# A change to a kernel

A Trainium2 kernel in Tile for eight cores. Each change is traced through the code before it is run; then its result is given, and at the end why.

## The inputs

From the reference program:

~~~python
D_MODEL = 1024
BATCH = 1
SEQ = 2048
DEPTH = 1
D_MIX = D_MODEL
D_CONV = D_MIX // 2
CONV_HEADS = 8
CONV_WIDTH = 3
D_POOL = D_MIX - D_CONV
POOL_WINDOWS = (2, 4, 8, 16)
N_POOL_GROUPS = len(POOL_WINDOWS)
D_POOL_GROUP = D_POOL // N_POOL_GROUPS
D_IN_PROJ = 3 * D_CONV + D_POOL
N_EXPERT_GROUPS = 4
EXPERTS_PER_GROUP = 8
N_EXPERTS = N_EXPERT_GROUPS * EXPERTS_PER_GROUP
TOP_K = 2
D_EXPERT = D_MODEL // 2
EXPERT_BLOCK = 128
D_PLE = 256
DEEPNORM_ALPHA = (2 * DEPTH) ** 0.25
DEEPNORM_BETA = (8 * DEPTH) ** -0.25
LN_EPS = 1e-5
kernel_name = "hybrid_conv_pool_hmoe_encoder"
_drawn_inputs = setup_float32
def setup_float32(seed: int = 0) -> dict:
    key = jax.random.key(0)
    ks = jax.random.split(key, 32)
    L, D = DEPTH, D_MODEL
    def nrm(k, shape, scale):
        return jax.random.normal(k, shape, jnp.float32) * scale
    return {
        "x": nrm(ks[0], (BATCH, SEQ, D), 1.0),
        "p": nrm(ks[1], (DEPTH, BATCH, SEQ, D_PLE), 1.0),
        "ln0_g": 1.0 + nrm(ks[2], (D,), 0.02),
        "ln0_b": nrm(ks[3], (D,), 0.02),
        "w_in": nrm(ks[4], (L, D, D_IN_PROJ), D ** -0.5),
        "b_in": nrm(ks[5], (L, D_IN_PROJ), 0.02),
        "conv_w": nrm(ks[6], (L, CONV_WIDTH, D_CONV), CONV_WIDTH ** -0.5),
        "pool_w": nrm(ks[7], (L, N_POOL_GROUPS, D_POOL_GROUP, D_POOL_GROUP), D_POOL_GROUP ** -0.5),
        "pool_scale": 1.0 + nrm(ks[8], (L, D_POOL), 0.02),
        "w_o": nrm(ks[9], (L, D_MIX, D), DEEPNORM_BETA * D_MIX ** -0.5),
        "ln1_g": 1.0 + nrm(ks[10], (L, D), 0.02),
        "ln1_b": nrm(ks[11], (L, D), 0.02),
        "w_router_group": nrm(ks[12], (L, D, N_EXPERT_GROUPS), D ** -0.5),
        "b_router_group": nrm(ks[13], (L, N_EXPERT_GROUPS), 0.01),
        "w_router_expert": nrm(ks[14], (L, N_EXPERT_GROUPS, D, EXPERTS_PER_GROUP), D ** -0.5),
        "b_router_expert": nrm(ks[15], (L, N_EXPERT_GROUPS, EXPERTS_PER_GROUP), 0.01),
        "w1": nrm(ks[16], (L, N_EXPERTS, D, D_EXPERT), D ** -0.5),
        "w3": nrm(ks[17], (L, N_EXPERTS, D, D_EXPERT), D ** -0.5),
        "w2": nrm(ks[18], (L, N_EXPERTS, D_EXPERT, D), DEEPNORM_BETA * D_EXPERT ** -0.5),
        "w_ple_gate": nrm(ks[19], (L, D, D), D ** -0.5),
        "b_ple_gate": nrm(ks[20], (L, D), 0.02),
        "w_ple_proj": nrm(ks[21], (L, D_PLE, D), DEEPNORM_BETA * D_PLE ** -0.5),
        "ln2_g": 1.0 + nrm(ks[22], (L, D), 0.02),
        "ln2_b": nrm(ks[23], (L, D), 0.02),
    }
def setup_float32(seed=0):
    import zlib
    import numpy as np
    out = dict(_drawn_inputs(seed))
    spreads = {}
    factors = {'b_in': 14.907,
     'pool_scale': 16.711,
     'b_router_group': 26.774,
     'b_router_expert': 21.541,
     'b_ple_gate': 29.364,
     'ln2_g': 22.755,
     'ln2_b': 23.357,
     'ln0_b': 4.147}
    for name, (base, spread) in spreads.items():
        noise = np.random.default_rng([zlib.crc32(name.encode()), seed]).standard_normal(out[name].shape)
        drawn = base * np.exp(spread * noise) if base else spread * noise
        out[name] = __import__('jax').numpy.asarray(drawn.astype(out[name].dtype))
    for name, factor in factors.items():
        out[name] = (out[name] * factor).astype(out[name].dtype)
    return out
def setup_inputs():
    return {k: jnp.asarray(v).astype(jnp.bfloat16) for k, v in setup_float32(0).items()}
~~~

## The kernel

This version passes the check below.

~~~python
import numpy as np
import concourse.bass as bass
import concourse.tile as tile
from concourse import mybir
from concourse.kernels.custom_comms.mesh import tile_mesh_allgather_device, tile_mesh_alltoall_device
F32 = mybir.dt.float32
BF = mybir.dt.bfloat16
I32 = mybir.dt.int32
U32 = mybir.dt.uint32
F16 = mybir.dt.float16
OP = mybir.AluOpType
ACT = mybir.ActivationFunctionType
AX = mybir.AxisListType
ALPHA = float(2 ** 0.25)
EPS = 1e-5
RG = [list(range(8))]
WINDOWS = (2, 4, 8, 16)
def input_shard_spec():
    return {"p": (None, None, ("core_a", "core_b", "hbm"), None)}
def _tables():
    t = np.arange(128)
    cols = {}
    parts = []
    off = 0
    def put(name, a):
        nonlocal off
        a = np.asarray(a, np.float32)
        parts.append(a)
        cols[name] = (off, off + a.shape[1])
        off += a.shape[1]
    put("ident", np.eye(128))
    put("ltri", (t[:, None] < t[None, :]).astype(np.float32))
    put("iota", np.broadcast_to(np.arange(128), (128, 128)))
    put("vals", t[:, None] + np.arange(8)[None, :] * 128 + 1)
    put("rmask", np.broadcast_to((np.arange(32) % 8 != 0), (128, 32)))
    sel = np.zeros((8, 32, 4), np.float32)
    for c in range(8):
        for g in range(4):
            sel[c, g * 8 + c, g] = 1.0
    core = np.zeros((8, 4 * 16 + 2), np.float32)
    for c in range(8):
        pos = c * 256 + np.concatenate([np.arange(8), np.arange(248, 256)])
        for g, w in enumerate(WINDOWS):
            left = w // 2
            right = w - 1 - left
            cnt = np.minimum(pos + right + 1, 2048) - np.maximum(pos - left, 0)
            core[c, 0:32].reshape(4, 8)[g] = (w / cnt.astype(np.float32))[:8]
            core[c, 32:64].reshape(4, 8)[g] = (w / cnt.astype(np.float32))[8:]
        core[c, 64] = 0.0 if c == 0 else 1.0
        core[c, 65] = 0.0 if c == 7 else 1.0
    return np.concatenate(parts, axis=1).astype(np.float32), cols, core, sel
def kernel(tc, ins, outs):
    nc = tc.nc
    V, S, G, T = nc.vector, nc.scalar, nc.gpsimd, nc.tensor
    out = outs[0]
    pid = nc.partition_id()
    tab, cols, core, sel = _tables()
    tab_d = nc.inline_tensor(tab, name="tab")
    core_d = nc.inline_tensor(core, name="coretab")
    sel_d = nc.inline_tensor(sel, name="seltab")
    import contextlib
    es = contextlib.ExitStack()
    with es:
        cp = es.enter_context(tc.tile_pool(name="const", bufs=1))
        wp = es.enter_context(tc.tile_pool(name="wts", bufs=12))
        xr = es.enter_context(tc.tile_pool(name="xr", bufs=1))
        sb = es.enter_context(tc.tile_pool(name="sb", bufs=2))
        sm = es.enter_context(tc.tile_pool(name="small", bufs=2))
        dp = es.enter_context(tc.tile_pool(name="dram", bufs=1, space=bass.MemoryType.DRAM))
        pp = es.enter_context(tc.tile_pool(name="psum", bufs=6, space=bass.MemoryType.PSUM))
        pc = es.enter_context(tc.tile_pool(name="psumc", bufs=2, space=bass.MemoryType.PSUM))
        chain = ("fp_", "tp1", "lg", "mt", "mp", "rk", "ip", "tpp")
        def bank(shape, dt, name):
            return (pc if name in chain else pp).tile(shape, dt, name=name, tag="b")
        x = ins["x"]
        xt = [cp.tile([128, 1024], BF, name=f"x{h}", tag="xs", bufs=2) for h in range(2)]
        xh = sb.tile([128, 1024], BF, name="xh", tag="t2", bufs=3)
        ct = cp.tile([128, tab.shape[1]], F32, name="ct")
        x0d = nc.sync.dma_start(out=xt[0][:], in_=x[0, bass.ds(pid * 256, 128), :])
        nc.scalar.dma_start(out=xh[0:8, :], in_=x[0, bass.ds((pid * 256 + 2040) % 2048, 8), :])
        nc.scalar.dma_start(out=xh[8:16, :], in_=x[0, bass.ds((pid * 256 + 256) % 2048, 8), :])
        x1d = nc.sync.dma_start(out=xt[1][:], in_=x[0, bass.ds(pid * 256 + 128, 128), :])
        nc.sync.dma_start(out=ct[:], in_=tab_d[:, :])
        def C(name):
            a, b = cols[name]
            return ct[:, a:b]
        stg = cp.tile([48, 128], BF, name="stg")
        r0 = 0
        for src in (ins["ln0_g"][:], ins["ln0_b"][:], ins["b_in"][0, :], ins["pool_scale"][0, :]):
            n_ = src.shape[0] // 128
            (nc.sync if r0 < 16 else nc.scalar).dma_start(out=stg[r0:r0 + n_, :], in_=src.rearrange("(k p) -> k p", p=128))
            r0 += n_
        nc.scalar.dma_start(out=stg[36:48, :], in_=ins["conv_w"][0].rearrange("j (c p) -> (j c) p", p=128))
        fv = cp.tile([128, 48], F32, name="fv")
        g0T, b0T, binT, pscT = fv[:, 0:8], fv[:, 8:16], fv[:, 16:32], fv[:, 32:36]
        cwf = fv[:, 36:48].rearrange("p (j c) -> p j c", c=4)
        def rowvec(name, src, n=1024, eng=G, **kw):
            t_ = cp.tile([128, n], BF, name=name, **kw)
            eng.dma_start(out=t_[:], in_=src.unsqueeze(0).broadcast_to([128, n]))
            return t_
        paced = [x0d, x1d]
        def after(i, j, why):
            tc.add_manual_dep(i.ins, j.ins.name, mybir.DependencyInfo(mybir.DependencyClass.Sync, mybir.DependencyReason.DATA), reason=why)
        gate = []
        def w_dma(dst, src):
            i = nc.sync.dma_start(out=dst, in_=src)
            if gate:
                after(i, gate.pop(), "gate weights")
            if len(paced) >= 2:
                tc.add_manual_dep(i.ins, paced[-2].ins.name, mybir.DependencyInfo(mybir.DependencyClass.Sync, mybir.DependencyReason.DATA), reason="pace weights")
            paced.append(i)
        def load_w(src, name):
            t_ = wp.tile([128, 4096], BF, name=name, tag="w")
            w_dma(t_[:].rearrange("p (a n) -> p a n", n=src.shape[-1]), src)
            return t_
        win = {}
        for u in (3, 0, 2, 1):
            win[u] = load_w(ins["w_in"][0, :, u * 512:(u + 1) * 512].rearrange("(k p) n -> p k n", p=128), f"win{u}")
        crt = cp.tile([128, 66], F32, name="crt")
        G.dma_start(out=crt[:], in_=core_d[bass.ds(pid, 1), :].broadcast_to([128, 66]))
        pw = cp.tile([128, 4, 128], BF, name="pw")
        G.dma_start(out=pw[:], in_=ins["pool_w"][0].rearrange("g c d -> c g d"))
        wo = [load_w(ins["w_o"][0, u * 512:(u + 1) * 512, :].rearrange("(k p) n -> p k n", p=128), f"wo{u}") for u in range(2)]
        g0R = rowvec("g0R", ins["ln0_g"][:], tag="gb", bufs=2)
        b0R = rowvec("b0R", ins["ln0_b"][:], tag="gb", bufs=2)
        g1R = rowvec("g1R", ins["ln1_g"][0, :], eng=nc.sync)
        b1R = rowvec("b1R", ins["ln1_b"][0, :], eng=nc.sync)
        wrb = cp.tile([128, 8, 36], BF, name="wrb")
        nc.sync.dma_start(out=wrb[:, :, 0:4], in_=ins["w_router_group"][0].rearrange("(k p) g -> p k g", p=128), allow_slow_non_contiguous=True)
        for g in range(4):
            nc.sync.dma_start(out=wrb[:, :, 4 + g * 8:12 + g * 8], in_=ins["w_router_expert"][0, g].rearrange("(k p) e -> p k e", p=128), allow_slow_non_contiguous=True)
        wr = cp.tile([128, 8, 36], F32, name="wr")
        G.tensor_copy(out=wr[:], in_=wrb[:])
        brb = cp.tile([128, 36], BF, name="brb")
        nc.sync.dma_start(out=brb[:, 0:4], in_=ins["b_router_group"][0:1, :].broadcast_to([128, 4]))
        nc.sync.dma_start(out=brb[:, 4:36], in_=ins["b_router_expert"][0].rearrange("g e -> (g e)").unsqueeze(0).broadcast_to([128, 32]))
        br = cp.tile([128, 36], F32, name="br")
        G.tensor_copy(out=br[:], in_=brb[:])
        bgr = cp.tile([1, 1024], BF, name="bgr")
        nc.sync.dma_start(out=bgr[:], in_=ins["b_ple_gate"][0:1, :])
        wpg = [load_w(ins["w_ple_gate"][0, u * 512:(u + 1) * 512, :].rearrange("(k p) n -> p k n", p=128), f"wpg{u}") for u in range(2)]
        wppt = wp.tile([128, 4096], BF, name="wpp", tag="w")
        wpp = wppt[:, 0:2048].rearrange("p (k n) -> p k n", n=1024)
        w_dma(wpp, ins["w_ple_proj"][0].rearrange("(k p) n -> p k n", p=128))
        pt = cp.tile([128, 2, 256], BF, name="pt")
        nc.sync.dma_start(out=pt[:], in_=ins["p"][0, 0].rearrange("(h p) c -> p h c", p=128))
        self_ = cp.tile([32, 4], F32, name="self")
        G.dma_start(out=self_[:], in_=sel_d[bass.ds(pid, 1), :, :].rearrange("o e g -> (o e) g"))
        selb = cp.tile([32, 4], BF, name="selb")
        G.tensor_copy(out=selb[:], in_=self_[:])
        XD = [dp.tile([1024, 1024], BF, name=f"X{h}") for h in range(2)]
        ew = {}
        def load_e(g, j):
            e = pid + g * 8
            src = ins[("w1", "w3", "w2")[j]][0, bass.ds(e, 1), :, :].rearrange("o (k p) n -> p (o k) n", p=128)
            ew[g, j] = load_w(src, f"e{g}{j}")[:].rearrange("p (k n) -> p k n", n=(512, 512, 1024)[j])
        for g, j in ((0, 0), (0, 1), (0, 2), (1, 0)):
            load_e(g, j)
        identb = cp.tile([128, 128], BF, name="identb")
        S.copy(out=identb[:], in_=C("ident"))
        ltrib = cp.tile([128, 128], BF, name="ltrib")
        G.tensor_copy(out=ltrib[:], in_=C("ltri"))
        onesb = cp.tile([128, 128], BF, name="onesb")
        G.memset(onesb[:], 1.0)
        def ln_mv(src, mv, n=128):
            st = sm.tile([128, 2, 6], F32, name="st")
            for i in range(2):
                V.bn_stats(out=st[:n, i, :], in_=src[:n, i * 512:(i + 1) * 512])
            V.bn_aggr(out=mv, in_=st[:n, :, :])
        def rsqrt(var, n):
            ve = sm.tile([128, 2, n], F32, name="ve")
            V.tensor_scalar(out=ve[:, 0, :], in0=var, scalar1=EPS, scalar2=None, op0=OP.add)
            it = sm.tile([128, n], I32, name="it")
            V.tensor_scalar(out=it[:], in0=ve[:, 0, :].bitcast(I32), scalar1=1, scalar2=None, op0=OP.logical_shift_right)
            rs = sm.tile([128, n], F32, name="rs")
            V.tensor_scalar(out=rs[:].bitcast(I32), in0=it[:], scalar1=-1.0, scalar2=float(0x5F3759DF), op0=OP.mult, op1=OP.add)
            V.tensor_scalar(out=ve[:, 1, :], in0=ve[:, 0, :], scalar1=-0.5, scalar2=None, op0=OP.mult)
            nt = sm.tile([128, n], F32, name="nt")
            for _ in range(3):
                if n == 1:
                    V.tensor_scalar(out=nt[:], in0=rs[:], scalar1=rs[:, 0:1], scalar2=ve[:, 1, 0:1], op0=OP.mult, op1=OP.mult)
                else:
                    V.tensor_tensor(out=nt[:], in0=rs[:], in1=rs[:], op=OP.mult)
                    V.tensor_tensor(out=nt[:], in0=nt[:], in1=ve[:, 1, :], op=OP.mult)
                V.scalar_tensor_tensor(out=rs[:], in0=nt[:], scalar=1.5, in1=rs[:], op0=OP.add, op1=OP.mult)
            return rs
        x0Tt = xr.tile([128, 4096], BF, name="x0T", tag="sB")
        x0T = x0Tt[:, 0:2176].rearrange("p (k n) -> p k n", n=272)
        mv3 = cp.tile([128, 3, 2], F32, name="mv3")
        V.memset(mv3[:], 1.0)
        for i, (src, n) in enumerate(((xt[0], 128), (xh, 16), (xt[1], 128))):
            ln_mv(src, mv3[:n, i, :], n)
        rs3 = rsqrt(mv3[:, :, 1], 3)
        fp_ = bank([128, 48], BF, "fp_")
        T.transpose(fp_[:], stg[:], identb[:48, :48])
        V.tensor_copy(out=fv[:], in_=fp_[:])
        nb = sm.tile([128, 1], F32, name="nb")
        V.scalar_tensor_tensor(out=nb[:], in0=mv3[:, 2, 0:1], scalar=-1.0, in1=rs3[:, 2:3], op0=OP.mult, op1=OP.mult)
        for i, (src, n) in enumerate(((xt[0], 128), (xh, 16), (xt[1], 128))):
            xn = sb.tile([128, 1024], BF, name="xn", tag="t2", bufs=3)
            if i == 2:
                S.activation(out=xn[:], in_=src[:], func=ACT.Identity, bias=nb[:, 0:1], scale=rs3[:, 2:3])
            else:
                V.tensor_scalar(out=xn[:n, :], in0=src[:n, :], scalar1=mv3[:n, i, 0:1], scalar2=rs3[:n, i:i + 1], op0=OP.subtract, op1=OP.mult)
            for q in range(2):
                tp = bank([128, 4, 128], BF, "tp")
                for k in range(4):
                    T.transpose(tp[:, k, :n], xn[:n, (4 * q + k) * 128:(4 * q + k + 1) * 128], identb[:n, :n])
                for k in range(4):
                    kk = 4 * q + k
                    if i == 1:
                        dst = x0T[:, kk, :].rearrange("p (a b) -> p a b", b=8)[:, 0:34:33, :]
                        sr = tp[:, k, 0:16].rearrange("p (a b) -> p a b", b=8)
                    else:
                        dst = x0T[:, kk, 8 + i * 64:136 + i * 64]
                        sr = tp[:, k, :]
                    if q == 0:
                        S.activation(out=dst, in_=sr, func=ACT.Identity, bias=b0T[:, kk:kk + 1], scale=g0T[:, kk:kk + 1])
                    else:
                        V.tensor_scalar(out=dst, in0=sr, scalar1=g0T[:, kk:kk + 1], scalar2=b0T[:, kk:kk + 1], op0=OP.mult, op1=OP.add)
        ax0 = []
        def resid(h):
            i = 2 * h
            a = cp.tile([128, 1024], F32, name=f"ax0_{h}")
            V.scalar_tensor_tensor(out=a[:], in0=xt[h][:], scalar=mv3[:, i, 0:1], in1=g0R[:], op0=OP.subtract, op1=OP.mult)
            V.scalar_tensor_tensor(out=a[:], in0=a[:], scalar=rs3[:, i:i + 1], in1=b0R[:], op0=OP.mult, op1=OP.add)
            ax0.append(a)
        yTt = xr.tile([128, 8192], BF, name="yT", tag="sA")
        yT = yTt[:, 0:2048].rearrange("p (h k n) -> p h k n", h=2, k=8)
        def zmm(dst, u, c, xs):
            w = win[u][:].rearrange("p (k n) -> p k n", n=512)
            for k in range(8):
                T.matmul(dst, lhsT=w[:, k, c * 128:(c + 1) * 128], rhs=xs[:, k, :], start=(k == 0), stop=(k == 7))
        def mixer(h):
            xs = x0T[:, :, h * 128:h * 128 + 144]
            msk = crt[:, 64 + h:65 + h]
            e0 = 0 if h == 0 else 136
            u4 = sb.tile([128, 4, 144], F32, name="u4", bufs=1)
            for q in range(2):
                up = bank([128, 2, 144], F32, "up")
                for c in range(2):
                    zmm(up[:, c, :], 3, 2 * q + c, xs)
                for c in range(2):
                    S.activation(out=u4[:, 2 * q + c, :], in_=up[:, c, :], func=ACT.Identity, bias=binT[:, 12 + 2 * q + c:13 + 2 * q + c], scale=1.0)
            V.tensor_scalar(out=u4[:, :, e0:e0 + 8], in0=u4[:, :, e0:e0 + 8], scalar1=msk, scalar2=None, op0=OP.mult)
            hh = sb.tile([128, 4, 144], F32, name="hh", bufs=1)
            v = sb.tile([128, 4, 144], F32, name="v", bufs=1)
            y = sb.tile([128, 4, 128], F32, name="y", bufs=1)
            for c in range(4):
                    p_ = bank([128, 3, 144], F32, "pz")
                    for j, u in ((0, 0), (1, 2), (2, 1)):
                        zmm(p_[:, j, :], u, c, xs)
                    S.activation(out=hh[:, c, :], in_=p_[:, 0, :], func=ACT.Identity, bias=binT[:, c:c + 1], scale=1.0)
                    V.scalar_tensor_tensor(out=v[:, c, :], in0=p_[:, 1, :], scalar=binT[:, 8 + c:9 + c], in1=hh[:, c, :], op0=OP.add, op1=OP.mult)
                    V.tensor_scalar(out=v[:, c, e0:e0 + 8], in0=v[:, c, e0:e0 + 8], scalar1=msk, scalar2=None, op0=OP.mult)
                    S.activation(out=y[:, c, :], in_=v[:, c, 7:135], func=ACT.Copy, scale=cwf[:, 0, c:c + 1])
                    V.scalar_tensor_tensor(out=y[:, c, :], in0=v[:, c, 8:136], scalar=cwf[:, 1, c:c + 1], in1=y[:, c, :], op0=OP.mult, op1=OP.add)
                    V.scalar_tensor_tensor(out=y[:, c, :], in0=v[:, c, 9:137], scalar=cwf[:, 2, c:c + 1], in1=y[:, c, :], op0=OP.mult, op1=OP.add)
                    V.scalar_tensor_tensor(out=yT[:, h, c, :], in0=p_[:, 2, 8:136], scalar=binT[:, 4 + c:5 + c], in1=y[:, c, :], op0=OP.add, op1=OP.mult)
            cur, n = u4, 144
            pd = sb.tile([128, 4, 128], BF, name="pd", bufs=1)
            zp = bank([128, 4, 128], F32, "zp")
            te = 0 if h == 0 else 120
            for c, w in enumerate(WINDOWS):
                st_ = w // 2
                n2 = n - st_
                nx = sb.tile([128, 4 - c, n2], F32, name=f"s{w}", bufs=1)
                src = cur[:, :, :] if c == 0 else cur[:, 1:, :]
                V.tensor_tensor(out=nx[:], in0=src[:, :, :n2], in1=src[:, :, st_:st_ + n2], op=OP.add)
                cur, n = nx, n2
                of = 8 - w // 2
                er = crt[:, h * 32 + c * 8:h * 32 + c * 8 + 8]
                V.tensor_tensor(out=nx[:, 0, of + te:of + te + 8], in0=nx[:, 0, of + te:of + te + 8], in1=er, op=OP.mult)
                V.scalar_tensor_tensor(out=pd[:, c, :], in0=nx[:, 0, of:of + 128], scalar=1.0 / w, in1=u4[:, c, 8:136], op0=OP.mult, op1=OP.subtract)
                T.matmul(zp[:, c, :], lhsT=pw[:, c, :], rhs=pd[:, c, :], start=True, stop=True)
            V.tensor_tensor(out=yT[:, h, 4:8, :], in0=zp[:], in1=pscT.unsqueeze(2).broadcast_to([128, 4, 128]), op=OP.mult)
        def route(h):
            mp = bank([128, 8, 4], F32, "mp")
            for r in range(8):
                T.matmul(mp[:, r, :], lhsT=mall[h][:, r, :], rhs=selb[:], start=True, stop=True)
            M = sm.tile([128, 32], F32, name="M")
            V.tensor_copy(out=M[:].rearrange("p (g r) -> p r g", g=4), in_=mp[:])
            Mb = sm.tile([128, 32], BF, name="Mb")
            V.tensor_copy(out=Mb[:], in_=M[:])
            inc = sm.tile([128, 32], F32, name="inc")
            V.tensor_tensor_scan(out=inc[:], data0=C("rmask"), data1=M[:], initial=0.0, op0=OP.mult, op1=OP.add)
            exc = sm.tile([128, 32], BF, name="exc")
            V.tensor_tensor(out=exc[:], in0=inc[:], in1=M[:], op=OP.subtract)
            rk = bank([128, 32], F32, "rk")
            T.matmul(rk[:], lhsT=ltrib[:], rhs=Mb[:], start=True, stop=False)
            T.matmul(rk[:], lhsT=onesb[:], rhs=exc[:], start=False, stop=True)
            mr = sm.tile([128, 32], F32, name="mr")
            V.tensor_tensor(out=mr[:], in0=M[:], in1=rk[:], op=OP.mult)
            rv = sm.tile([128, 8], F32, name="rv")
            V.tensor_reduce(out=rv[:], in_=mr[:].rearrange("p (g r) -> p r g", g=4), axis=AX.X, op=OP.add)
            B = sm.tile([128, 8, 4], F16, name="B")
            V.tensor_tensor(out=B[:], in0=M[:].rearrange("p (g r) -> p r g", g=4), in1=C("vals").unsqueeze(2).broadcast_to([128, 8, 4]), op=OP.mult)
            A = sb.tile([128, 8, 128], F16, name="A", tag="ad", bufs=1)
            V.tensor_tensor(out=A[:], in0=rv[:].unsqueeze(2).broadcast_to([128, 8, 128]), in1=C("iota").unsqueeze(1).broadcast_to([128, 8, 128]), op=OP.is_equal)
            ip = bank([128, 4], F32, "ip")
            for r in range(8):
                T.matmul(ip[:], lhsT=A[:, r, :], rhs=B[:, r, :], start=(r == 0), stop=(r == 7))
            idx = cp.tile([128, 4], I32, name=f"idx{h}")
            V.tensor_scalar(out=idx[:], in0=ip[:], scalar1=-1.0, scalar2=None, op0=OP.add)
            xgt = xr.tile([128, 8192 if h == 0 else 4096], BF, name=f"xg{h}", tag=("sA", "sB")[h])
            xg = xgt[:, 0:4096].rearrange("p (g n) -> p g n", n=1024)
            G.memset(xg, 0.0)
            for g in range(4):
                gi_ = G.indirect_dma_start(out=xg[:, g, :], out_offset=None, in_=XD[h][:, :], in_offset=bass.IndirectOffsetOnAxis(ap=idx[:, g:g + 1].bitcast(U32), axis=0), bounds_check=1023, oob_is_err=False)
                if h == 0 and g == 0:
                    gate.append(gi_)
            return xg, idx
        def experts(h, xg, idx, gs=range(4)):
            for g in gs:
                w1, w3, w2 = ew[g, 0], ew[g, 1], ew[g, 2]
                xT = sb.tile([128, 8, 128], BF, name="xT", tag="t2", bufs=3)
                for q in range(2):
                    xp = bank([128, 4, 128], BF, "xp")
                    for k in range(4):
                        T.transpose(xp[:, k, :], xg[:, g, (4 * q + k) * 128:(4 * q + k + 1) * 128], identb[:])
                    if q == 0:
                        S.copy(out=xT[:, 0:4, :], in_=xp[:])
                    else:
                        V.tensor_copy(out=xT[:, 4:8, :], in_=xp[:])
                hp = [bank([128, 4, 128], F32, "hp") for _ in range(2)]
                for j, w in ((0, w1), (1, w3)):
                    for m in range(4):
                        for k in range(8):
                            T.matmul(hp[j][:, m, :], lhsT=w[:, k, m * 128:(m + 1) * 128], rhs=xT[:, k, :], start=(k == 0), stop=(k == 7))
                sl = sb.tile([128, 512], F32, name="sl", tag="sl")
                S.activation(out=sl[:], in_=hp[0][:].rearrange("p m n -> p (m n)"), func=ACT.Silu)
                hT = sb.tile([128, 4, 128], BF, name="hT")
                V.tensor_tensor(out=hT[:].rearrange("p m n -> p (m n)"), in0=sl[:], in1=hp[1][:].rearrange("p m n -> p (m n)"), op=OP.mult)
                ys = sb.tile([128, 1024], BF, name="ys", tag="ys", bufs=3)
                for n in range(2):
                    yp = bank([128, 512], F32, "yp")
                    for m in range(4):
                        T.matmul(yp[:], lhsT=hT[:, m, :], rhs=w2[:, m, n * 512:(n + 1) * 512], start=(m == 0), stop=(m == 3))
                    if n == 0:
                        S.copy(out=ys[:, 0:512], in_=yp[:])
                    else:
                        V.tensor_copy(out=ys[:, 512:1024], in_=yp[:])
                G.indirect_dma_start(out=XD[h][:, :], out_offset=bass.IndirectOffsetOnAxis(ap=idx[:, g:g + 1].bitcast(U32), axis=0), in_=ys[:], in_offset=None, bounds_check=1023, oob_is_err=False)
        def ple(h):
            for n in range(2):
                ns = slice(n * 512, (n + 1) * 512)
                gt = bank([128, 512], F32, "gt")
                pj = bank([128, 512], F32, "pj")
                for k in range(8):
                    w = wpg[k // 4][:].rearrange("p (k n) -> p k n", n=1024)
                    T.matmul(gt[:], lhsT=x1Tb[h][:, k, :], rhs=w[:, k % 4, ns], start=(k == 0), stop=False)
                T.matmul(gt[:], lhsT=onesb[0:1, :], rhs=bgr[0:1, ns], start=False, stop=True)
                for k in range(2):
                    T.matmul(pj[:], lhsT=pT[:, k, h * 128:(h + 1) * 128], rhs=wpp[:, k, ns], start=(k == 0), stop=(k == 1))
                sg = sb.tile([128, 512], F32, name="sg", tag="sl")
                S.activation(out=sg[:], in_=gt[:], func=ACT.Tanh, scale=0.5)
                G.tensor_scalar(out=sg[:], in0=sg[:], scalar1=0.5, scalar2=0.5, op0=OP.mult, op1=OP.add)
                V.tensor_tensor(out=sg[:], in0=sg[:], in1=pj[:], op=OP.mult)
                V.scalar_tensor_tensor(out=base[h][:, ns], in0=base[h][:, ns], scalar=ALPHA, in1=sg[:], op0=OP.mult, op1=OP.add)
        def give_back(h):
            rct = xr.tile([128, 8192], BF, name="recv", tag="sA")
            rc = rct[:].rearrange("p (r f) -> p r f", f=1024)
            tile_mesh_alltoall_device(tc, rc, XD[h][:, :], "R (S t) f -> S t R f", sizes={"t": 128}, replica_groups=RG, stream=f"r{h}")
            dg = sb.tile([128, 8, 128], BF, name="dg", tag="ad", bufs=1)
            for c in range(8):
                V.tensor_scalar(out=dg[:, c, :], in0=identb[:], scalar1=gate8[h][:, c:c + 1], scalar2=None, op0=OP.mult)
            t2 = base[h]
            for n in range(2):
                fp = bank([128, 512], F32, "fp")
                for c in range(8):
                    T.matmul(fp[:], lhsT=dg[:, c, :], rhs=rc[:, c, n * 512:(n + 1) * 512], start=(c == 0), stop=(c == 7))
                V.tensor_tensor(out=t2[:, n * 512:(n + 1) * 512], in0=t2[:, n * 512:(n + 1) * 512], in1=fp[:], op=OP.add)
            mv = sm.tile([128, 2], F32, name="mv")
            ln_mv(t2, mv[:])
            rs = rsqrt(mv[:, 1:2], 1)
            V.tensor_scalar(out=t2[:], in0=t2[:], scalar1=mv[:, 0:1], scalar2=rs[:, 0:1], op0=OP.subtract, op1=OP.mult)
            V.tensor_tensor(out=t2[:], in0=t2[:], in1=g2R[:], op=OP.mult)
            ot = sb.tile([128, 1024], BF, name="ot", tag="ys", bufs=3)
            V.tensor_tensor(out=ot[:], in0=t2[:], in1=b2R[:], op=OP.add)
            oat = xr.tile([128, 8192], BF, name="oall", tag="sA")
            oa = oat[:].rearrange("p (r f) -> p r f", f=1024)
            tile_mesh_allgather_device(tc, oa, ot[:], "R p f -> S p R f", replica_groups=RG, stream=f"o{h}")
            nc.sync.dma_start(out=out[0].rearrange("(r b t) f -> t r b f", r=8, b=2)[:, :, h, :], in_=oa)
        base = []
        gate8 = []
        routed = []
        mall = []
        x1Tb = []
        for h in range(2):
            mixer(h)
            resid(h)
            if h == 1:
                routed.append(route(0))
                for g, j in ((2, 1), (2, 2), (3, 0), (3, 1), (3, 2)):
                    load_e(g, j)
                g2R = rowvec("g2R", ins["ln2_g"][0, :], eng=nc.sync)
                b2R = rowvec("b2R", ins["ln2_b"][0, :], eng=nc.sync)
            t1 = ax0[h]
            for n in range(2):
                mx = bank([128, 512], F32, "mx")
                for k in range(8):
                    w = wo[k // 4][:].rearrange("p (k n) -> p k n", n=1024)
                    T.matmul(mx[:], lhsT=yT[:, h, k, :], rhs=w[:, k % 4, n * 512:(n + 1) * 512], start=(k == 0), stop=(k == 7))
                V.scalar_tensor_tensor(out=t1[:, n * 512:(n + 1) * 512], in0=ax0[h][:, n * 512:(n + 1) * 512], scalar=ALPHA, in1=mx[:], op0=OP.mult, op1=OP.add)
            mv = sm.tile([128, 2], F32, name="mv")
            ln_mv(t1, mv[:])
            rs = rsqrt(mv[:, 1:2], 1)
            x1 = t1
            V.scalar_tensor_tensor(out=x1[:], in0=t1[:], scalar=mv[:, 0:1], in1=g1R[:], op0=OP.subtract, op1=OP.mult)
            V.scalar_tensor_tensor(out=x1[:], in0=x1[:], scalar=rs[:, 0:1], in1=b1R[:], op0=OP.mult, op1=OP.add)
            sd = cp.tile([128, 1024], BF, name=f"send{h}", tag="xs", bufs=2)
            sdi = S.copy(out=sd[:], in_=x1[:])
            tile_mesh_allgather_device(tc, XD[h][:, :].rearrange("(r p) f -> r p f", p=128), sd[:], "R p f -> S R p f", replica_groups=RG, stream=f"x{h}")
            if h == 0:
                gate.append(sdi)
                for g, j in ((1, 1), (1, 2), (2, 0)):
                    load_e(g, j)
            base.append(x1)
            x1f = sb.tile([128, 8, 128], F32, name="x1f", tag="f4", bufs=1)
            xb = cp.tile([128, 8, 128], BF, name=f"x1T{h}")
            for q in range(2):
                tp = bank([128, 4, 128], F32, "tp1")
                for k in range(4):
                    T.transpose(tp[:, k, :], x1[:, (4 * q + k) * 128:(4 * q + k + 1) * 128], C("ident"))
                if q == 0:
                    S.copy(out=x1f[:, 0:4, :], in_=tp[:])
                    S.copy(out=xb[:, 0:4, :], in_=tp[:])
                else:
                    V.tensor_copy(out=x1f[:, 4:8, :], in_=tp[:])
                    V.tensor_copy(out=xb[:, 4:8, :], in_=tp[:])
            lg = bank([128, 36], F32, "lg")
            for k in range(8):
                T.matmul(lg[:], lhsT=x1f[:, k, :], rhs=wr[:, k, :], start=(k == 0), stop=(k == 7))
            L = sm.tile([128, 44], F32, name="L")
            V.memset(L[:, 36:44], -1e30)
            V.tensor_tensor(out=L[:, 0:36], in0=lg[:], in1=br[:], op=OP.add)
            gp = sm.tile([128, 8], F32, name="gp")
            V.memset(gp[:, 4:8], -1e30)
            V.tensor_copy(out=gp[:, 0:4], in_=L[:, 0:4])
            g8 = sm.tile([128, 8], F32, name="g8")
            V.max(out=g8[:], in_=gp[:])
            gi = sm.tile([128, 8], U32, name="gi")
            V.max_index(out=gi[:], in_max=g8[:], in_values=gp[:])
            gif = sm.tile([128, 1], F32, name="gif")
            V.tensor_copy(out=gif[:], in_=gi[:, 0:1])
            th = sm.tile([128, 4], F32, name="th")
            V.tensor_scalar(out=th[:], in0=L[:, 0:4], scalar1=g8[:, 0:1], scalar2=0.5, op0=OP.subtract, op1=OP.mult)
            S.activation(out=th[:], in_=th[:], func=ACT.Tanh)
            den = sm.tile([128, 4], F32, name="den")
            V.tensor_scalar(out=den[:], in0=th[:], scalar1=-1.0, scalar2=1.0, op0=OP.mult, op1=OP.add)
            V.reciprocal(out=den[:], in_=den[:])
            V.scalar_tensor_tensor(out=den[:], in0=th[:], scalar=1.0, in1=den[:], op0=OP.add, op1=OP.mult)
            gw = sm.tile([128, 1], F32, name="gw")
            V.tensor_reduce(out=gw[:], in_=den[:], axis=AX.X, op=OP.add)
            V.reciprocal(out=gw[:], in_=gw[:])
            pen = sm.tile([128, 4], F32, name="pen")
            V.tensor_scalar(out=pen[:], in0=C("iota")[:, 0:4], scalar1=gif[:, 0:1], scalar2=None, op0=OP.is_equal)
            V.tensor_scalar(out=pen[:], in0=pen[:], scalar1=1e30, scalar2=-1e30, op0=OP.mult, op1=OP.add)
            me = sm.tile([128, 32], F32, name="me")
            V.tensor_tensor(out=me[:].rearrange("p (g e) -> p g e", e=8), in0=L[:, 4:36].rearrange("p (g e) -> p g e", e=8), in1=pen[:].unsqueeze(2).broadcast_to([128, 4, 8]), op=OP.add)
            e8 = sm.tile([128, 8], F32, name="e8")
            V.max(out=e8[:], in_=me[:])
            ei = sm.tile([128, 8], U32, name="ei")
            V.max_index(out=ei[:], in_max=e8[:], in_values=me[:])
            eif = sm.tile([128, 2], F32, name="eif")
            V.tensor_copy(out=eif[:], in_=ei[:, 0:2])
            oh = sm.tile([128, 2, 32], F32, name="oh")
            for j in range(2):
                V.tensor_scalar(out=oh[:, j, :], in0=C("iota")[:, 0:32], scalar1=eif[:, j:j + 1], scalar2=None, op0=OP.is_equal)
            msk = sm.tile([128, 32], BF, name="msk")
            V.tensor_tensor(out=msk[:], in0=oh[:, 0, :], in1=oh[:, 1, :], op=OP.add)
            mt = bank([32, 128], BF, "mt")
            T.transpose(mt[:], msk[:], identb[:])
            ms = cp.tile([32, 128], BF, name=f"ms{h}")
            V.tensor_copy(out=ms[:], in_=mt[:])
            ma = cp.tile([32, 8, 128], BF, name=f"mall{h}")
            tile_mesh_allgather_device(tc, ma[:], ms[:], "R p f -> S p R f", replica_groups=RG, stream=f"m{h}")
            x1Tb.append(xb)
            mall.append(ma)
            dd = sm.tile([128, 1], F32, name="dd")
            V.tensor_tensor(out=dd[:], in0=e8[:, 0:1], in1=e8[:, 1:2], op=OP.subtract)
            S.activation(out=dd[:], in_=dd[:], func=ACT.Tanh, scale=0.5)
            ww = sm.tile([128, 2], F32, name="ww")
            V.tensor_scalar(out=ww[:, 0:1], in0=dd[:], scalar1=0.5, scalar2=0.5, op0=OP.mult, op1=OP.add)
            V.tensor_scalar(out=ww[:, 1:2], in0=dd[:], scalar1=-0.5, scalar2=0.5, op0=OP.mult, op1=OP.add)
            V.tensor_scalar(out=ww[:], in0=ww[:], scalar1=gw[:, 0:1], scalar2=None, op0=OP.mult)
            gg = sm.tile([128, 32], F32, name="gg")
            V.tensor_scalar(out=gg[:], in0=oh[:, 0, :], scalar1=ww[:, 0:1], scalar2=None, op0=OP.mult)
            V.scalar_tensor_tensor(out=gg[:], in0=oh[:, 1, :], scalar=ww[:, 1:2], in1=gg[:], op0=OP.mult, op1=OP.add)
            g8c = cp.tile([128, 8], F32, name=f"g8c{h}")
            V.tensor_reduce(out=g8c[:], in_=gg[:].rearrange("p (g c) -> p c g", c=8), axis=AX.X, op=OP.add)
            gate8.append(g8c)
        pT = cp.tile([128, 2, 256], BF, name="pT")
        for h in range(2):
            tp = bank([128, 2, 128], BF, "tpp")
            for k in range(2):
                T.transpose(tp[:, k, :], pt[:, h, k * 128:(k + 1) * 128], identb[:])
            S.copy(out=pT[:, :, h * 128:(h + 1) * 128], in_=tp[:])
        ple(0)
        ple(1)
        routed.append(route(1))
        experts(0, *routed[0])
        experts(1, *routed[1], gs=range(0, 3))
        give_back(0)
        experts(1, *routed[1], gs=range(3, 4))
        give_back(1)
~~~

## The check

Each version is built for the chip and then run in the instruction-level simulator with its race detector on. The run must end, and the outputs must be finite and agree with the reference within bounds. A version can fail by a data race, a semaphore race, a deadlock, NaN or inf, wrong values, a read of memory that it has not written, or a refusal by the build. The simulator fills memory that was never written with NaN and refuses most reads of bytes that still belong to an earlier tile. Tile gives a tile its slot at its first write; tiles of one tag take their slots in the order in which the code first writes them, while other ready work may be reordered; a deadlock over slots is found when the kernel is built.

## Change 1, to the kernel above

~~~diff
--- before.py
+++ after.py
@@ -2,6 +2,8 @@
 import concourse.bass as bass
 import concourse.tile as tile
 from concourse import mybir
+from concourse.libnrt import PhysicalAddress
+from concourse.replica_groups import get_dma_mask_from_physical, logical_to_physical_core_id
 from concourse.kernels.custom_comms.mesh import tile_mesh_allgather_device, tile_mesh_alltoall_device
 F32 = mybir.dt.float32
 BF = mybir.dt.bfloat16
@@ -62,7 +64,7 @@
     es = contextlib.ExitStack()
     with es:
         cp = es.enter_context(tc.tile_pool(name="const", bufs=1))
-        wp = es.enter_context(tc.tile_pool(name="wts", bufs=12))
+        wp = es.enter_context(tc.tile_pool(name="wts", bufs=13))
         xr = es.enter_context(tc.tile_pool(name="xr", bufs=1))
         sb = es.enter_context(tc.tile_pool(name="sb", bufs=2))
         sm = es.enter_context(tc.tile_pool(name="small", bufs=2))
@@ -225,7 +227,7 @@
             V.scalar_tensor_tensor(out=a[:], in0=xt[h][:], scalar=mv3[:, i, 0:1], in1=g0R[:], op0=OP.subtract, op1=OP.mult)
             V.scalar_tensor_tensor(out=a[:], in0=a[:], scalar=rs3[:, i:i + 1], in1=b0R[:], op0=OP.mult, op1=OP.add)
             ax0.append(a)
-        yTt = xr.tile([128, 8192], BF, name="yT", tag="sA")
+        yTt = xr.tile([128, 4096], BF, name="yT", tag="sA")
         yT = yTt[:, 0:2048].rearrange("p (h k n) -> p h k n", h=2, k=8)
         def zmm(dst, u, c, xs):
             w = win[u][:].rearrange("p (k n) -> p k n", n=512)
@@ -302,7 +304,7 @@
                 T.matmul(ip[:], lhsT=A[:, r, :], rhs=B[:, r, :], start=(r == 0), stop=(r == 7))
             idx = cp.tile([128, 4], I32, name=f"idx{h}")
             V.tensor_scalar(out=idx[:], in0=ip[:], scalar1=-1.0, scalar2=None, op0=OP.add)
-            xgt = xr.tile([128, 8192 if h == 0 else 4096], BF, name=f"xg{h}", tag=("sA", "sB")[h])
+            xgt = xr.tile([128, 4096], BF, name=f"xg{h}", tag=("sA", "sB")[h])
             xg = xgt[:, 0:4096].rearrange("p (g n) -> p g n", n=1024)
             G.memset(xg, 0.0)
             for g in range(4):
@@ -310,37 +312,41 @@
                 if h == 0 and g == 0:
                     gate.append(gi_)
             return xg, idx
-        def experts(h, xg, idx, gs=range(4)):
-            for g in gs:
-                w1, w3, w2 = ew[g, 0], ew[g, 1], ew[g, 2]
-                xT = sb.tile([128, 8, 128], BF, name="xT", tag="t2", bufs=3)
-                for q in range(2):
-                    xp = bank([128, 4, 128], BF, "xp")
-                    for k in range(4):
-                        T.transpose(xp[:, k, :], xg[:, g, (4 * q + k) * 128:(4 * q + k + 1) * 128], identb[:])
-                    if q == 0:
-                        S.copy(out=xT[:, 0:4, :], in_=xp[:])
-                    else:
-                        V.tensor_copy(out=xT[:, 4:8, :], in_=xp[:])
-                hp = [bank([128, 4, 128], F32, "hp") for _ in range(2)]
-                for j, w in ((0, w1), (1, w3)):
-                    for m in range(4):
-                        for k in range(8):
-                            T.matmul(hp[j][:, m, :], lhsT=w[:, k, m * 128:(m + 1) * 128], rhs=xT[:, k, :], start=(k == 0), stop=(k == 7))
-                sl = sb.tile([128, 512], F32, name="sl", tag="sl")
-                S.activation(out=sl[:], in_=hp[0][:].rearrange("p m n -> p (m n)"), func=ACT.Silu)
-                hT = sb.tile([128, 4, 128], BF, name="hT")
-                V.tensor_tensor(out=hT[:].rearrange("p m n -> p (m n)"), in0=sl[:], in1=hp[1][:].rearrange("p m n -> p (m n)"), op=OP.mult)
-                ys = sb.tile([128, 1024], BF, name="ys", tag="ys", bufs=3)
-                for n in range(2):
-                    yp = bank([128, 512], F32, "yp")
-                    for m in range(4):
-                        T.matmul(yp[:], lhsT=hT[:, m, :], rhs=w2[:, m, n * 512:(n + 1) * 512], start=(m == 0), stop=(m == 3))
-                    if n == 0:
-                        S.copy(out=ys[:, 0:512], in_=yp[:])
-                    else:
-                        V.tensor_copy(out=ys[:, 512:1024], in_=yp[:])
-                G.indirect_dma_start(out=XD[h][:, :], out_offset=bass.IndirectOffsetOnAxis(ap=idx[:, g:g + 1].bitcast(U32), axis=0), in_=ys[:], in_offset=None, bounds_check=1023, oob_is_err=False)
+        def up_phase(h, g):
+            xg, idx = routed[h]
+            w1, w3 = ew[g, 0], ew[g, 1]
+            xT = sb.tile([128, 8, 128], BF, name="xT", tag="t2", bufs=3)
+            for q in range(2):
+                xp = bank([128, 4, 128], BF, "xp")
+                for k in range(4):
+                    T.transpose(xp[:, k, :], xg[:, g, (4 * q + k) * 128:(4 * q + k + 1) * 128], identb[:])
+                if q == 0:
+                    S.copy(out=xT[:, 0:4, :], in_=xp[:])
+                else:
+                    V.tensor_copy(out=xT[:, 4:8, :], in_=xp[:])
+            hp = [bank([128, 4, 128], F32, "hp") for _ in range(2)]
+            for j, w in ((0, w1), (1, w3)):
+                for m in range(4):
+                    for k in range(8):
+                        T.matmul(hp[j][:, m, :], lhsT=w[:, k, m * 128:(m + 1) * 128], rhs=xT[:, k, :], start=(k == 0), stop=(k == 7))
+            sl = sb.tile([128, 512], F32, name="sl", tag="sl")
+            S.activation(out=sl[:], in_=hp[0][:].rearrange("p m n -> p (m n)"), func=ACT.Silu)
+            hT = sb.tile([128, 4, 128], BF, name="hT")
+            V.tensor_tensor(out=hT[:].rearrange("p m n -> p (m n)"), in0=sl[:], in1=hp[1][:].rearrange("p m n -> p (m n)"), op=OP.mult)
+            return hT
+        def down_phase(h, g, hT):
+            xg, idx = routed[h]
+            w2 = ew[g, 2]
+            ys = sb.tile([128, 1024], BF, name="ys", tag="ys", bufs=3)
+            for n in range(2):
+                yp = bank([128, 512], F32, "yp")
+                for m in range(4):
+                    T.matmul(yp[:], lhsT=hT[:, m, :], rhs=w2[:, m, n * 512:(n + 1) * 512], start=(m == 0), stop=(m == 3))
+                if n == 0:
+                    S.copy(out=ys[:, 0:512], in_=yp[:])
+                else:
+                    V.tensor_copy(out=ys[:, 512:1024], in_=yp[:])
+            G.indirect_dma_start(out=XD[h][:, :], out_offset=bass.IndirectOffsetOnAxis(ap=idx[:, g:g + 1].bitcast(U32), axis=0), in_=ys[:], in_offset=None, bounds_check=1023, oob_is_err=False)
         def ple(h):
             for n in range(2):
                 ns = slice(n * 512, (n + 1) * 512)
@@ -357,30 +363,48 @@
                 G.tensor_scalar(out=sg[:], in0=sg[:], scalar1=0.5, scalar2=0.5, op0=OP.mult, op1=OP.add)
                 V.tensor_tensor(out=sg[:], in0=sg[:], in1=pj[:], op=OP.mult)
                 V.scalar_tensor_tensor(out=base[h][:, ns], in0=base[h][:, ns], scalar=ALPHA, in1=sg[:], op0=OP.mult, op1=OP.add)
-        def give_back(h):
-            rct = xr.tile([128, 8192], BF, name="recv", tag="sA")
-            rc = rct[:].rearrange("p (r f) -> p r f", f=1024)
-            tile_mesh_alltoall_device(tc, rc, XD[h][:, :], "R (S t) f -> S t R f", sizes={"t": 128}, replica_groups=RG, stream=f"r{h}")
+        def ship_back(h):
+            rc = [wp.tile([128, 4096], BF, name=f"recv{n}", tag="w")[:].rearrange("p (r f) -> p r f", f=512) for n in range(2)]
+            with tc.collective(replica_groups=RG, shared_outs=rc, sems=2, stream=f"r{h}") as cc:
+                for n in range(2):
+                    inc = cc.remote_dma_broadcast_einops(rc[n], XD[h][:, n * 512:(n + 1) * 512], remote_sem=cc.sems[n], rearrange="R (S t) f -> S t R f", sizes={"t": 128})
+                    cc.wait_inc(cc.sems[n], inc, acquire=[rc[n]])
+            return rc
+        def combine(h, rc):
             dg = sb.tile([128, 8, 128], BF, name="dg", tag="ad", bufs=1)
             for c in range(8):
                 V.tensor_scalar(out=dg[:, c, :], in0=identb[:], scalar1=gate8[h][:, c:c + 1], scalar2=None, op0=OP.mult)
             t2 = base[h]
+            st = sm.tile([128, 2, 6], F32, name="st")
             for n in range(2):
+                ns = slice(n * 512, (n + 1) * 512)
                 fp = bank([128, 512], F32, "fp")
                 for c in range(8):
-                    T.matmul(fp[:], lhsT=dg[:, c, :], rhs=rc[:, c, n * 512:(n + 1) * 512], start=(c == 0), stop=(c == 7))
-                V.tensor_tensor(out=t2[:, n * 512:(n + 1) * 512], in0=t2[:, n * 512:(n + 1) * 512], in1=fp[:], op=OP.add)
+                    T.matmul(fp[:], lhsT=dg[:, c, :], rhs=rc[n][:, c, :], start=(c == 0), stop=(c == 7))
+                V.tensor_tensor(out=t2[:, ns], in0=t2[:, ns], in1=fp[:], op=OP.add)
+                V.bn_stats(out=st[:, n, :], in_=t2[:, ns])
             mv = sm.tile([128, 2], F32, name="mv")
-            ln_mv(t2, mv[:])
+            V.bn_aggr(out=mv[:], in_=st[:])
             rs = rsqrt(mv[:, 1:2], 1)
-            V.tensor_scalar(out=t2[:], in0=t2[:], scalar1=mv[:, 0:1], scalar2=rs[:, 0:1], op0=OP.subtract, op1=OP.mult)
-            V.tensor_tensor(out=t2[:], in0=t2[:], in1=g2R[:], op=OP.mult)
             ot = sb.tile([128, 1024], BF, name="ot", tag="ys", bufs=3)
-            V.tensor_tensor(out=ot[:], in0=t2[:], in1=b2R[:], op=OP.add)
-            oat = xr.tile([128, 8192], BF, name="oall", tag="sA")
-            oa = oat[:].rearrange("p (r f) -> p r f", f=1024)
-            tile_mesh_allgather_device(tc, oa, ot[:], "R p f -> S p R f", replica_groups=RG, stream=f"o{h}")
-            nc.sync.dma_start(out=out[0].rearrange("(r b t) f -> t r b f", r=8, b=2)[:, :, h, :], in_=oa)
+            oa = [wp.tile([128, 4096], BF, name=f"oall{n}", tag="w")[:].rearrange("p (r f) -> p r f", f=512) for n in range(2)]
+            with tc.collective(replica_groups=RG, shared_outs=oa, sems=2, stream=f"o{h}") as cc:
+                for n in range(2):
+                    ns = slice(n * 512, (n + 1) * 512)
+                    V.scalar_tensor_tensor(out=t2[:, ns], in0=t2[:, ns], scalar=mv[:, 0:1], in1=g2R[:, ns], op0=OP.subtract, op1=OP.mult)
+                    V.scalar_tensor_tensor(out=ot[:, ns], in0=t2[:, ns], scalar=rs[:, 0:1], in1=b2R[:, ns], op0=OP.mult, op1=OP.add)
+                for arm in tc.SwitchCoreId([mybir.EngineType.Pool]):
+                    r = arm.logical % 8
+                    t = logical_to_physical_core_id(arm.logical - r, arm.node_id_4)
+                    to = PhysicalAddress.from_phys(t)
+                    for n in range(2):
+                        cc.remote_dma(oa[n][:, r, :], ot[:, n * 512:(n + 1) * 512], remote_sem=cc.sems[n], pid=to.pnc, routing_id=to.rid, dma_engine_mask=get_dma_mask_from_physical(arm.pa.phys, t))
+                    if r == 0:
+                        total = sum(get_dma_mask_from_physical(logical_to_physical_core_id(arm.logical + q, arm.node_id_4), t).bit_count() for q in range(8))
+                        for n in range(2):
+                            cc.wait_inc(cc.sems[n], total, acquire=[oa[n]])
+            for n in range(2):
+                nc.sync.dma_start(out=out[0].rearrange("(r b t) f -> t r b f", r=8, b=2)[:, :, h, n * 512:(n + 1) * 512], in_=oa[n])
         base = []
         gate8 = []
         routed = []
@@ -499,8 +523,16 @@
         ple(0)
         ple(1)
         routed.append(route(1))
-        experts(0, *routed[0])
-        experts(1, *routed[1], gs=range(0, 3))
-        give_back(0)
-        experts(1, *routed[1], gs=range(3, 4))
-        give_back(1)
+        pend = None
+        rcs = {}
+        for h, g in [(h, g) for h in range(2) for g in range(4)]:
+            hT = up_phase(h, g)
+            if pend:
+                down_phase(*pend)
+                if pend[:2] == (0, 3):
+                    rcs[0] = ship_back(0)
+                if pend[:2] == (1, 1):
+                    combine(0, rcs[0])
+            pend = (h, g, hT)
+        down_phase(*pend)
+        combine(1, ship_back(1))
~~~

### Trace

1. Hunks in order.
 - Imports: `PhysicalAddress`, `get_dma_mask_from_physical`, `logical_to_physical_core_id`.
 - Pool `wts`: 12 to 13 slots of 8 KiB.
 - Tag `sA`: `yT` and `xg0` shrink from 8192 to 4096 bf16 elements.
 - `experts` splits into `up_phase` and `down_phase`, which hand `hT` over.
 - `give_back` splits into `ship_back` (tiles `recv0/1`, tag `w`, two semaphores) and `combine` (tiles `oall0/1`, tag `w`, two semaphores, sends per core).
 - The tail runs a loop with a one-trip lag between up and down.

2. Space. `wts` grows by 4096 × 2 B = 8192 B per partition. Tag `sA` had its largest tile at 8192 × 2 = 16384 B and now has 8192 B, since `recv` and `oall` left it. The net change is zero. `yT` needs 2 × 8 × 128 = 2048 elements and `xg` needs 4 × 1024 = 4096, so both fit.

3. Do the 13 slots of tag `w` run into a cycle? The writes in order are win 4, wo 2, wpg 2, wpp 1, and experts (0,0), (0,1), (0,2), (1,0), which makes 13, all with fresh slots. The eight later expert loads reuse the slots of win, wo and wpg; the last users of those are `mixer(1)`, the `mx` matmuls and `ple(1)`, none of which needs a late expert weight. Twelve expert tiles plus wpp then fill all 13 slots.

4. `recv0` and `recv1` of half 0 are tiles 22 and 23. The tail trips are: up(0,0); up(0,1), down(0,0); and so on to up(1,0), down(0,3), `ship_back(0)`. The first recv tile can take wpp's slot after `ple(1)`. The second needs an expert slot. `ew[0,0]` and `ew[0,1]` have their last use in up(1,0), which stands before `ship_back(0)`. That is enough: three slots for two tiles.

5. `combine(0)` follows up(1,2) and down(1,1). By then `ew[1,0]`, `ew[1,1]`, `ew[2,0]`, `ew[2,1]`, `ew[0,2]` and `ew[1,2]` are also finished, so `oall0/1` find slots. After down(1,3) every weight is dead for the second pair. No slot cycle appears.

6. Can the lag overrun `hT` or `ys`? `hT` has the pool's two buffers. In trip (0,1) the second `hT` is written while the first is still read by down(0,0); the third, in trip (0,2), comes after down(0,0) in the code. Two are live at most. `ys` and `ot` share three buffers, and each `ys` is released by its scatter. `sl` is read by the multiply in its own trip.

7. PSUM: one up phase asks for two `xp` and two `hp` banks, a down phase for two `yp`, all single-bank tiles of the six-buffer tag `b`. `hp` holds 4 × 128 fp32 = 2 KiB, exactly one bank. `fp` is not among `chain`, so it uses the same pool. Each matmul group runs from `start=(k == 0)` to its stop before the next group opens in that bank, so no partial sum loses its bits.

8. Are the scatters complete before shipping? `down_phase(0, 3, hT)` writes `XD[0]` by indirect DMA and `ship_back(0)` reads column halves of the same tile `XD[0]`. A tracked tile links write and read. `XD[0]` is not touched later. The indices and the row layout `(S t)` are unchanged, with f = 512 in `rc[n]`: 8 × 512 = 4096.

9. Values in `combine`. `rc[n][:, c, :]` supplies the 512 columns formerly sliced from 1024. `bn_stats` runs on each half after its add, then `bn_aggr` over [128, 2, 6], the same data as `ln_mv`. Then `(t2 - mean) * g2R` and `* rs + b2R` equal the former three instructions algebraically. One PSUM input (`fp`) per Vector add is legal.

10. The exchange in `ship_back`: on each semaphore the send precedes `cc.wait_inc(cc.sems[n], inc, acquire=[rc[n]])`. A core waiting on semaphore 0 has already issued its own send for n = 0, so no circle of cores is visible. The body of `tc.collective` is not printed; the readiness of peers' slots is its matter.

11. The output exchange. In an arm, `r = arm.logical % 8` and `t = logical_to_physical_core_id(arm.logical - r, ...)`. For r = 0, 3 and 7 the target is logical core 0 each time. Core 3 writes `oa[n][:, 3, :]` on core 0, core 7 writes row 7 there. Nobody addresses cores 1 to 7.

12. The wait matches that: `if r == 0` sums the engine counts from q = 0..7 to core 0 and waits per half. For core 0 all eight rows of `oa[0]` and `oa[1]` are filled, acquired, and then read. Both semaphores get one transfer per sender, so the total agrees with the masks of the sends.

13. Who writes `oa` on core 3 before its first read there? The removed `tile_mesh_allgather_device(tc, oa, ot[:], ...)` filled `oa` on every core. Its replacement sends only to core 0, and core 3's arm contains two sends and no wait. After the switch, outside any arm and any test of r, stands `nc.sync.dma_start(out=out[0]..., in_=oa[n])`. All eight cores execute it.

14. On core 3, then, the DMA reads 128 × 4096 elements of `oall0` that no instruction wrote under that name. `oall0` sits in a slot of tag `w` that earlier held a weight or `recv` tile. Does `shared_outs=oa` write anything? It names the destination, but no printed line places data there, and the `acquire` exists only for r = 0. The bytes are an earlier tile's, which the simulator refuses, or unwritten ones.

15. Could only core 0's result matter? The printed lines do not say which core's `out` is compared. That would explain the root-only gather, but the read on cores 1 to 7 happens regardless, and the stated refusal concerns the read itself.

16. Weighing: slots, space, PSUM and arithmetic close. What stands is the read of `oa` on seven cores, reached on every schedule in `combine(0)`, before any comparison of values. The forecast is a refused read of stale or unwritten bytes; the doubt is whether the unseen collective claims the tile and whether only core 0 is judged.

Verdict before the run: it reads memory that it has not written, or goes out of bounds (chance of passing: 42 in 100).

### Result

The version read memory that it had not written, or went out of bounds.

~~~text
concourse.bass_interp.WorkerFailure: Worker process crashed during simulation: 2 (exit code 1), 3 (exit code 1), 4 (exit code 1), 5 (exit code 1), 6 (exit code 1), 7 (exit code 1), 8 (exit code 1)
Worker 2 raised RuntimeError: Attempt to read data for sbuf tensor oall0_1915 (id: 208) accessed memory that's potentially conflicting with
- e01_195 (line 115, id: 36)
(The other workers' errors are in this exception's `raised`, and on stderr.)
~~~

## Trying a fix

Steps 13 and 14 found it: workers 2 to 8, likely logical cores 1 to 7, read `oall0_1915` in the unconditional output DMA, over bytes of `e01_195`. The root-only target is the fault; both halves must reach every core, since each stores `out`.

~~~diff
--- before.py
+++ after.py
@@ -394,14 +394,7 @@
                     V.scalar_tensor_tensor(out=t2[:, ns], in0=t2[:, ns], scalar=mv[:, 0:1], in1=g2R[:, ns], op0=OP.subtract, op1=OP.mult)
                     V.scalar_tensor_tensor(out=ot[:, ns], in0=t2[:, ns], scalar=rs[:, 0:1], in1=b2R[:, ns], op0=OP.mult, op1=OP.add)
-                for arm in tc.SwitchCoreId([mybir.EngineType.Pool]):
-                    r = arm.logical % 8
-                    t = logical_to_physical_core_id(arm.logical - r, arm.node_id_4)
-                    to = PhysicalAddress.from_phys(t)
-                    for n in range(2):
-                        cc.remote_dma(oa[n][:, r, :], ot[:, n * 512:(n + 1) * 512], remote_sem=cc.sems[n], pid=to.pnc, routing_id=to.rid, dma_engine_mask=get_dma_mask_from_physical(arm.pa.phys, t))
-                    if r == 0:
-                        total = sum(get_dma_mask_from_physical(logical_to_physical_core_id(arm.logical + q, arm.node_id_4), t).bit_count() for q in range(8))
-                        for n in range(2):
-                            cc.wait_inc(cc.sems[n], total, acquire=[oa[n]])
+                for n in range(2):
+                    inc = cc.remote_dma_broadcast_einops(oa[n], ot[:, n * 512:(n + 1) * 512], remote_sem=cc.sems[n], rearrange="R p f -> S p R f")
+                    cc.wait_inc(cc.sems[n], inc, acquire=[oa[n]])
             for n in range(2):
                 nc.sync.dma_start(out=out[0].rearrange("(r b t) f -> t r b f", r=8, b=2)[:, :, h, n * 512:(n + 1) * 512], in_=oa[n])
~~~

Every core now receives eight rows of 512 columns in both `oall` tiles, and its output DMA waits for the announced count, so no stale byte is read. Tiles, slots and semaphores stay as many as before. The call form is the one in `ship_back` with the removed all-gather's pattern. Risks are an SBUF source slice that the call may refuse, and a later fault in `combine(1, ...)` or the slot handovers that the crash hid. Chance of passing: 80 in 100.

The patched version was refused by the build.

~~~text
ValueError: Output dimensions contain unknown symbols: ["S"]
~~~

### A second try, on top of the first

The first fault stands as diagnosed; the patch fell short before anything ran. The message refuses the pattern of the new call: `S` stands on the output side of `R p f -> S p R f` only, and `rearrange=` admits no symbol that its input lacks. In `ship_back`, `R (S t) f -> S t R f` has `S` on both sides, so that call builds. An all-gather repeats one source for all receivers, which a rearrangement does not express. A repair has to fill both `oall` tiles on every core by a call that accepts this pattern. `tile_mesh_allgather_device` accepts the very string for `ms` and the former `oall`, from SBUF sources without `sizes`. It is called once per half, each with its own stream, replacing the hand-opened collective. The halves, the fused Vector instructions and the `w` slots stay.

~~~diff
--- before.py
+++ after.py
@@ -389,12 +389,9 @@
             ot = sb.tile([128, 1024], BF, name="ot", tag="ys", bufs=3)
             oa = [wp.tile([128, 4096], BF, name=f"oall{n}", tag="w")[:].rearrange("p (r f) -> p r f", f=512) for n in range(2)]
-            with tc.collective(replica_groups=RG, shared_outs=oa, sems=2, stream=f"o{h}") as cc:
-                for n in range(2):
-                    ns = slice(n * 512, (n + 1) * 512)
-                    V.scalar_tensor_tensor(out=t2[:, ns], in0=t2[:, ns], scalar=mv[:, 0:1], in1=g2R[:, ns], op0=OP.subtract, op1=OP.mult)
-                    V.scalar_tensor_tensor(out=ot[:, ns], in0=t2[:, ns], scalar=rs[:, 0:1], in1=b2R[:, ns], op0=OP.mult, op1=OP.add)
-                for n in range(2):
-                    inc = cc.remote_dma_broadcast_einops(oa[n], ot[:, n * 512:(n + 1) * 512], remote_sem=cc.sems[n], rearrange="R p f -> S p R f")
-                    cc.wait_inc(cc.sems[n], inc, acquire=[oa[n]])
+            for n in range(2):
+                ns = slice(n * 512, (n + 1) * 512)
+                V.scalar_tensor_tensor(out=t2[:, ns], in0=t2[:, ns], scalar=mv[:, 0:1], in1=g2R[:, ns], op0=OP.subtract, op1=OP.mult)
+                V.scalar_tensor_tensor(out=ot[:, ns], in0=t2[:, ns], scalar=rs[:, 0:1], in1=b2R[:, ns], op0=OP.mult, op1=OP.add)
+                tile_mesh_allgather_device(tc, oa[n], ot[:, ns], "R p f -> S p R f", replica_groups=RG, stream=f"o{h}{n}")
             for n in range(2):
                 nc.sync.dma_start(out=out[0].rearrange("(r b t) f -> t r b f", r=8, b=2)[:, :, h, n * 512:(n + 1) * 512], in_=oa[n])
~~~

The helper already builds with this pattern, and its result is read directly by later instructions in `route` and, before the change, by the output DMA. Here it fills 8 × 512 columns per half on all cores, so the read of `oall` is covered. Four output streams replace two, each likely with its own semaphores, which could exceed a limit. The column slice as source is new to the helper, and faults after `combine(0, ...)` have not yet been seen. Chance of passing: 82 in 100.

The patched version passed the check.

The patch cures the fault: all cores now receive the bytes that they store. It gives up the root-only send, its imports now idle, and two-semaphore output collectives. The first text's "must reach every core" is too strong, and so is the second try's "A repair has to fill both `oall` tiles on every core": a store on core 0 alone might do if only its `out` counts. The message of change 1's run shows the read only for worker 2 and does not name the reading instruction; the output DMA is the only printed instruction that reads `oall0`. The first patch guessed at an unprinted signature. The second rests on the body of `tile_mesh_allgather_device`, which is not printed; the run bears out that the reads of both `oall` tiles are covered. The patched version was not run on a chip.

## Why change 1 failed

The rule is the stated check: the simulator refuses most reads of bytes that still belong to an earlier tile, this one among them, and neither `shared_outs=oa` nor an announced count writes any. Before the change, the all-gather filled `oall` on every core ahead of the store.

Nothing in the printed code makes a chip check which tile owns a byte, so on the seven cores those DMAs would only move leftover bytes into `out`, while core 0's rows arrive in the failing version as well (not run). If only core 0 counts, the checker alone objects.

The trace in hindsight. The forecast was right. Steps 13 and 14 decided it, with steps 11 and 12 for the single target; step 14's "earlier held a weight" is borne out by the message.

Step 10 is false in "A core waiting on semaphore 0": `cc.wait_inc` by default executes nothing and holds no engine; later uses of the acquired `rc[n]` wait. Its conclusion survives. Step 12 errs in the same way with "waits per half": in core 0's arm `cc.wait_inc` only announces the counts, and it is the store of `oa` after the switch that waits for them. On the other seven cores the join pads the count, so the store there does not hang and goes on to read bytes that nobody sent.

Step 12's agreement of the total rests on left-out increment rules. The result settles the doubt whether `shared_outs=oa` claims the bytes for the reader: it does not. Step 15's doubt about whose output counts stays open, since the patched version fills `oa` on every core.

To carry over. When an all-gather is narrowed to a send to one core, check that every core which still reads the destination tile also receives data in it or has already written that tile; otherwise send to all of them, or let only the receiving core read.
